# A change to a kernel

A Trainium2 kernel in raw Bass. Each change is traced through the code before it is run; then its result is given, and at the end why.

## The inputs

From the reference program:

~~~python
D_MODEL = 1024
BATCH = 1
SEQ = 1024
DEPTH = 2
HEAD_DIM = 64
GRID_W = 64
RMS_EPS = 1e-6
NEG = -1e30
A_HEADS = 8
B_HEADS = 8
DILATED_BRANCHES = ((128, 1), (512, 4), (2048, 16))
WIN_BLOCK = 128
NA_ROWS = 8
NA_COLS = 16
C_HEADS = 16
Q_LORA = 384
KV_LORA = 128
QK_NOPE = 64
QK_ROPE = 32
V_DIM = 64
ROPE_THETA = 10000.0
Q_BLOCK = 128
T5_BUCKETS = 32
T5_MAX_DIST = 1024
T5_HEADS = max(A_HEADS, C_HEADS)
D_FF = -(-8 * D_MODEL // (3 * 256)) * 256
N_EVEN = (DEPTH + 1) // 2
N_ODD = DEPTH // 2
kernel_name = "hybrid_dilated_natten_mla_encoder"
_drawn_inputs = setup_inputs
def setup_inputs(seed: int = 0) -> dict:
    key = jax.random.key(seed)
    ks = jax.random.split(key, 20)
    f32 = jnp.float32
    def w(k, shape, fan_in):
        return jax.random.normal(k, shape, f32) * (fan_in ** -0.5)
    def gain(k, shape):
        return 1.0 + 0.01 * jax.random.normal(k, shape, f32)
    mix_a_b = (A_HEADS + B_HEADS) * HEAD_DIM
    return {
        "x": jax.random.normal(ks[0], (BATCH, SEQ, D_MODEL), f32),
        "t5_table": 0.1 * jax.random.normal(ks[1], (T5_BUCKETS, T5_HEADS), f32),
        "attn_norm": gain(ks[2], (DEPTH, D_MODEL)),
        "ffn_norm": gain(ks[3], (DEPTH, D_MODEL)),
        "even_w_in": w(ks[4], (N_EVEN, D_MODEL, 3 * mix_a_b), D_MODEL),
        "na_rpb": 0.1 * jax.random.normal(ks[5], (N_EVEN, B_HEADS, 2 * NA_ROWS - 1, 2 * NA_COLS - 1), f32),
        "even_w_out": w(ks[6], (N_EVEN, mix_a_b, D_MODEL), mix_a_b),
        "odd_w_in": w(ks[7], (N_ODD, D_MODEL, Q_LORA + KV_LORA + QK_ROPE), D_MODEL),
        "mla_q_norm": gain(ks[8], (N_ODD, Q_LORA)),
        "mla_w_uq": w(ks[9], (N_ODD, Q_LORA, C_HEADS * (QK_NOPE + QK_ROPE)), Q_LORA),
        "mla_kv_norm": gain(ks[10], (N_ODD, KV_LORA)),
        "mla_w_uk": w(ks[11], (N_ODD, KV_LORA, C_HEADS * QK_NOPE), KV_LORA),
        "mla_w_uv": w(ks[12], (N_ODD, KV_LORA, C_HEADS * V_DIM), KV_LORA),
        "odd_w_out": w(ks[13], (N_ODD, C_HEADS * V_DIM, D_MODEL), C_HEADS * V_DIM),
        "ffn_w_gate": w(ks[14], (DEPTH, D_MODEL, D_FF), D_MODEL),
        "ffn_w_up": w(ks[15], (DEPTH, D_MODEL, D_FF), D_MODEL),
        "ffn_w_down": w(ks[16], (DEPTH, D_FF, D_MODEL), D_FF),
        "final_norm": gain(ks[17], (D_MODEL,)),
    }
def setup_inputs(seed=0):
    import zlib
    import numpy as np
    out = dict(_drawn_inputs(seed))
    spreads = {}
    factors = {'t5_table': 4.676,
     'attn_norm': 8.0,
     'ffn_norm': 5.646,
     'na_rpb': 4.706,
     'mla_q_norm': 8.0,
     'mla_kv_norm': 8.0,
     'final_norm': 5.748}
    for name, (base, spread) in spreads.items():
        noise = np.random.default_rng([zlib.crc32(name.encode()), seed]).standard_normal(out[name].shape)
        drawn = base * np.exp(spread * noise) if base else spread * noise
        out[name] = __import__('jax').numpy.asarray(drawn.astype(out[name].dtype))
    for name, factor in factors.items():
        out[name] = (out[name] * factor).astype(out[name].dtype)
    return out
~~~

## The kernel

This version passes the check below. Parts that the changes do not touch are left out, as marked.

~~~python
from contextlib import ExitStack
import concourse.bass as bass
from concourse import mybir
F32 = mybir.dt.float32
F32R = mybir.dt.float32r
ALU = mybir.AluOpType
ACT = mybir.ActivationFunctionType
P = 128
SEQ = 1024
DM = 1024
KT = DM // P
HALF = SEQ // 2
QB = SEQ // P
# ... lines 14 to 18 left out
QT, KVT, ROPE = 3, 1, 32
# ... lines 20 to 28 left out
NSTEP = 2 * QB
PAIRS = 8
# ... lines 31 to 37 left out
ONEHOT, T5E, VREL, PADT = 0, 2 * SEQ, 4 * SEQ, 6 * SEQ
# ... lines 39 to 41 left out
BLOCKS = {"gate": (4, 5, 0, 1), "up": (0, 1, 2, 3), "down": (2, 3, 4, 5)}
# ... lines 43 to 51 left out
def a_window(i):
    return 0, SEQ, (QB - 1 - i) * P
def times(n, d):
    return {k: n * v for k, v in d.items()}
NORM = {"sq": 16, "sqm": 12, "ms": 2, "turn": 2, "sr": 2, "inv": 2, "rr": 2}
NORM_F = {"sq": 16, "sqm": 14, "ms": 2, "turn": 2, "sr": 2, "inv": 2, "rr": 2, "nt": 16, "cp": 16, "tt": 16, "nh": 32, "nl": 32}
# ... lines 58 to 63 left out
PROJ = {"st0": 8, "st1": 8, "whi": 16, "ws": 16, "sc": 16, "xa": 16,
        "xr0": 2, "xr1": 3, "xr2": 3, "ol0": 3, "ol1": 3, "ol2": 1, "ol3": 1, "eh": 7, "el": 7, "nh": 1, "nl": 1}
LOOP = {"sb0": 2, "sb1": 2, "sb2": 2, "sb3": 2, "sb4": 2, "sb5": 2, "whi": UNITS, "ws": UNITS, "sm": 8, "pu": 14,
        "post": 14, "pc": 2, "sl": 4, "pr": 4, "ah": 4, "al": 4, "dn": 16, "xa": 16}
FFN = times(NFF - 1, LOOP)
for _k, _v in (("sb0", 3), ("sb1", 3), ("sb2", 4), ("sb3", 4), ("sb4", 3), ("sb5", 3), ("whi", 20), ("ws", 20),
               ("pu", 16), ("sl", 4), ("pr", 4), ("ah", 4), ("al", 4), ("dn", 16), ("xa", 16)):
# ... lines 71 to 77 stand in the diff
    ("ffn_0", FFN),
    ("norm_a1", {**NORM, "nh": 16, "nl": 16, "pk": 1}),
    ("latent", {"lw0": 1, "lw1": 1, "lw2": 1, "lw3": 1, "lw4": 1, "whi": 5, "ws": 5, "lt": 10, "raw": 10, "sq": 8,
                "sqm": 4, "ms": 4, "turn": 4, "sr": 4, "inv": 4, "rr": 4, "nt": 8, "nh": 8, "nl": 8, "cs": 5, "rp": 8, "kr_hi": 2,
# ... lines 82 to 98 left out
def at(phase, sem, n, it=0, per=0):
    unit = 16 if sem in DMAS else 1
    v = (BASE[phase].get(sem, 0) + n) * unit
    assert v > 0
    return v if per == 0 else it * (per * unit) + v
def filler_even(t):
    pair, x = (t - 5) // NSTEP + 1, (t - 5) % NSTEP
# ... lines 106 to 114 left out
def filler_c(t):
    pair, x = t // NSTEP + 1, t % NSTEP
# ... lines 117 to 125 left out
    return 6 * PAIRS + 8 * pair + (ORDER_C if pair else FIRST_ORDER_C).index(n) + 1
def left_c(pair, n):
    return 4 * PAIRS + 4 * pair + PLAIN_C.index(n) + 1
# ... lines 129 to 135 stand in the diff
def flipped(ap):
    return ap.rearrange("p (b c) -> p b c", c=P)[:, :, ::-1]
def blocks(ap):
    return ap.rearrange("p (b c) -> p b c", c=P)
def build(nc, x, t5, gains, w_even, rpb, w_even_out, w_odd, w_uq, w_uk, w_uv, w_odd_out, w_gate, w_up,
          w_down, eye, flip, onehot, cos, sin, mask_b, out):
    ctx = ExitStack()
    with ctx:
        def sb(name, shape, dt):
            return ctx.enter_context(nc.sbuf_tensor(name, shape, dt))
        xT = sb("xT", [P, KT * SEQ], F32)
        row = sb("row", [P, SEQ], F32)
        rstd = sb("rstd", [P, SEQ], F32)
        eye_t = sb("eye_t", [P, P], F32)
        flip_t = sb("flip_t", [P, P], F32)
        ones = sb("ones", [P, P], F32)
        gain = sb("gain", [P, 44], F32)
        eps = sb("eps", [P, 1], F32)
# ... lines 154 to 156 left out
        with ExitStack() as shared:
            def sh(name, shape, dt):
                return shared.enter_context(nc.sbuf_tensor(name, shape, dt))
# ... lines 160 to 178 left out
        pt = sb("pt", [P, 6 * SEQ], F32R)
# ... lines 180 to 190 left out
        psS = [ctx.enter_context(nc.psum_tensor(f"psS{b}", [P, SEQ], F32)) for b in range(2)]
        psD_all = ctx.enter_context(nc.psum_tensor("psD", [P, 4 * HALF], F32))
        psD = [psD_all[:, b * HALF:(b + 1) * HALF] for b in range(4)]
        psT, ps_o, ps_p = psD[0:2], psD[2], psD[3]
# ... lines 195 to 204 left out
        def gated(f, h):
            return (row, rstd)[f][:, h * HALF:(h + 1) * HALF]
# ... lines 207 to 217 left out
        heads = nc.dram_tensor("heads", (DM, SEQ), F32, kind="Internal").ap()
        rel_a = nc.dram_tensor("rel_a", (8, REL), F32, kind="Internal").ap()
        rel_c = nc.dram_tensor("rel_c", (16, REL), F32, kind="Internal").ap()
# ... lines 221 to 229 stand in the diff
                                  for j in range(1, KT)]
        def plain(eng):
            eng.sem_inc(S["passed"], 1)
        def wslot(w, s):
            return W[:, w, s, :] if w < 2 else kq[:, s, :]
        def even_w(pair, c, s):
            return pt[:, s * SEQ:(s + 1) * SEQ] if pair == 0 and c == 2 else W[:, (3 * pair + c) % 2, s, :]
# ... lines 237 to 240 left out
        def column_bank(q):
            if q == 0:
                return psD[3]
            b = (q - 1) % 4 if q < KT else q % 2
            return psS[b // 2][:, b % 2 * HALF:(b % 2 + 1) * HALF]
# ... lines 246 to 255 left out
        def c_buffer(pair, n):
            if pair == 0 and n < 3:
                o = (SEQ, TB_0 + TW, 2 * SEQ)[n]
                return xT[:, o:o + SEQ].rearrange("p (s t) -> p s t", s=2).bitcast(F32R), "ev2"
            if pair == 0 and n == 3:
                return hT[:, :, QT, 0:HALF], "ev2"
            if n in FIRST_C or pair == 0:
# ... lines 263 to 277 stand in the diff
            return times_r[B11][:, d, s, :]
        def square_place(h, j):
            if j == 0:
                return rstd[:, h * HALF:(h + 1) * HALF]
            return sums[:, h, :] if j == KT - 1 else mid[:, j % 4, :]
        root_last = (psS[1][:, HALF:SEQ], psD[0])
        def turned_row(h):
            return row[:, h * HALF:(h + 1) * HALF]
        def first_of_32(a):
            return a[:, ::32]
        def latent_w(c, s):
            if c == 4:
                return kq[:, 8, s * KT * ROPE:(s + 1) * KT * ROPE]
            return (W[:, 1, s, :], pt[:, (2 + s) * SEQ:(3 + s) * SEQ], kq[:, 4 + s, :], kq[:, 6 + s, :])[c]
# ... lines 292 to 305 left out
        def _(sp):
            def load_x(j):
                sp.dma_start(xin[:, j, :], x[:, j * SEQ:(j + 1) * SEQ]).then_inc(S[f"xl{j}"], 16)
            def tables():
                sp.wait_ge(S["rpb_in"], 16)
                sp.dma_start(offs[:, :], xT[0:120, PADT:PADT + PADW]).then_inc(S["scr"], 16)
                sp.wait_ge(S["tc"], at("load", "tc", 2))
                sp.dma_start(rel_a[:, :], xT[0:8, VREL:VREL + REL]).then_inc(S["scr"], 16)
# ... lines 314 to 354 left out
            def drain_loads(ph, t0, step, w, src, done):
                if step == 2:
                    if t0:
                        sp.wait_ge(S["r_rot"], 2 * PAIRS)
                    sp.wait_ge(S["prod"], done)
                    for q in range(2):
                        column_weights(ph, w, q)
                    early_heads(ph, t0, (0, 1, 2, 3, 4, 5), ("scored", t0 + TILES - 2 * QB))
                if step == 9:
                    early_heads(ph, t0, (6,), ("scored", t0 + TILES - QB))
                    sp.wait_ge(S["biased"], t0 + TILES - QB)
                    if t0 == 0:
                        sp.wait_ge(S["b_tab"], 2 * QB)
                    early_x(ph, src, 0, (7, 3))
                if step == 11:
                    column_weights(ph, w, 2)
                if step == 13:
                    column_weights(ph, w, 3)
# ... lines 373 to 383 stand in the diff
                    rows = slice(e * HD, (e + 1) * HD)
                    if c == 0:
                        for d in range(2):
                            sp.dma_start(kh[d * HD:(d + 1) * HD, cols].bitcast(F32), b[rows, 0, :].bitcast(F32)).then_inc(sem, 16)
                            sp.dma_start(kl[d * HD:(d + 1) * HD, cols].bitcast(F32), b[rows, 1, :].bitcast(F32)).then_inc(sem, 16)
                    else:
                        sp.dma_start(q[0:HD, cols].bitcast(F32), b[rows, 0, :].bitcast(F32)).then_inc(sem, 16)
                        sp.dma_start(q[HD:P, cols].bitcast(F32), b[rows, 1, :].bitcast(F32)).then_inc(sem, 16)
# ... lines 392 to 396 left out
                load_x(j)
            even_weights(2)
            tables()
# ... lines 400 to 407 stand in the diff
            for t in range(TILES + 6):
                pair, step = t // NSTEP, t % NSTEP
                if t >= 6 and t % 2 == 0:
                    store_head(0, (t - 6) // 2)
                if t and filler_even(t - 1) and filler_even(t - 1)[2] and filler_even(t - 1)[1] < 4:
                    move_even(*filler_even(t - 1)[0:2])
# ... lines 414 to 425 left out
                if t >= (PAIRS - 1) * NSTEP:
                    drain_loads("proj_0", 0, t - (PAIRS - 1) * NSTEP, w_even_out, x, 6 * PAIRS)
# ... lines 428 to 491 left out
            def move_c(pair, n, first=None):
                kind, h = n // 2, n % 2
                cols = slice(h * HALF, (h + 1) * HALF)
                b, sem = c_buffer(pair, n)
# ... lines 496 to 499 left out
                for e in range(2) if first is None else (first,):
                    sem = S[("ev4" if n in (3, 5) else "ev3") if pair == 0 and e == 0 else c_buffer(pair, n)[1]]
# ... lines 502 to 560 left out
        def _(pool):
# ... lines 562 to 676 left out
            def column_of_latents(n):
                c = SPLIT_C[n]
                b, cols = (0, 2, 4, 2, 0)[n], KT * (P if c < 4 else ROPE)
# ... lines 680 to 742 left out
        def _(pe):
            def h_of(s, k, h):
                return hT[:, s, k, h * HALF:(h + 1) * HALF]
            def mean_of_part(ph, part, to):
                h = 1 - part
                if part:
                    pe.wait_ge(S["sr"], at(ph, "sr", 1))
                pe.wait_ge(S["sqm"], at(ph, "sqm", 6 * (part + 1)))
# ... lines 751 to 762 stand in the diff
                    pe.wait_ge(S["biased"], t0 + t - 1)
                q0 = t % QB * P
                ops = operands(t // QB)
                for c in range(0, nk, HALF):
                    w = min(HALF, nk - c)
                    for n, (q, k) in enumerate(ops):
                        mm = pe.matmul(psS[t % 2][:, c:c + w], q[:, q0:q0 + P], k[:, k0 + c:k0 + c + w],
                                       start=n == 0, stop=n == len(ops) - 1)
                mm.then_inc(S["scored"], 1)
            def turn_scores(t0, t, window):
# ... lines 773 to 775 left out
                for b, (j0, j1) in enumerate(((0, cut), (cut, nt))):
                    if t:
                        pe.wait_ge(S["p_lo"], 2 * (t0 + t - 1) + b + 1)
                    for j in range(j0, j1):
                        mm = pe.transpose(psT[b][:, (j - j0) * P:(j - j0 + 1) * P], score(t)[:, j * P:(j + 1) * P],
                                          flip_t[:, :])
                    mm.then_inc(S["turned"], 1)
            def values(t0, g, window):
# ... lines 784 to 792 left out
                for j in range(nk // P):
                    for s in range(2):
                        mm = pe.matmul(blocks(ps_o[:, 0:256]), vv[:, k0 // P + j, g // 4 % 2, :],
                                       PT[:, s, j, units, :], start=n == 0, stop=n == 2 * nk // P - 1)
                        n += 1
                mm.then_inc(S["pv"], 1)
            def turn_v(t0, pair, h):
                n = t0 // 8 + 2 * pair + h
                pe.wait_ge(S["v_row"], n + 1)
                if h:
                    pe.wait_ge(S["v_lo"], n)
                elif pair:
                    pe.wait_ge(S["v_row"], n + 2)
                for j in range(4):
                    o = h * HALF + j * P
                    mm = pe.transpose(ps_p[:, j * P:(j + 1) * P], row[:, o:o + P], eye_t[:, :])
                mm.then_inc(S["v_turn"], 1)
            def even_product(pair, n, part):
                c, h = n // 2, n % 2
                if part == 0:
                    pe.wait_ge(S["ws"], at("even", "ws", 2 * (3 * pair + c) + 2))
                    if pair:
                        if n == 0:
                            pe.wait_ge(S["v_lo"], 2 * pair)
                        elif n < 5:
# ... lines 818 to 825 stand in the diff
                    pe.matmul(o, hi[:, w], h_of(0, k, h), start=k == 0, stop=False)
                    pe.matmul(o, hi[:, w], h_of(1, k, h), start=False, stop=False)
                    mm = pe.matmul(o, lo[:, w], h_of(0, k, h), start=False, stop=k == KT - 1)
                if part:
                    mm.then_inc(S["prod"], 1)
# ... lines 831 to 833 left out
            def column(ph, t0, q, k0, k1):
                h, o = q // KT, column_bank(q)
                if k0 == 0:
# ... lines 837 to 839 left out
                    elif q < 5:
                        pe.wait_ge(S["biased"], t0 + TILES - (q < 3))
                    elif q < KT:
# ... lines 843 to 845 left out
                for k in range(k0, k1):
                    if q == 0 and k < EARLY:
                        pe.wait_ge(S["el"], at(ph, "el", k + 1))
                    if q == 0 and k == EARLY:
                        pe.wait_ge(S["nl"], at(ph, "nl", 1))
                    w = slice(k * P, (k + 1) * P)
                    pe.matmul(o, column_w(q, 0)[:, w], h_of(0, k, h), start=k == 0, stop=False)
                    pe.matmul(o, column_w(q, 0)[:, w], h_of(1, k, h), start=False, stop=False)
                    mm = pe.matmul(o, column_w(q, 1)[:, w], h_of(0, k, h), start=False, stop=k == KT - 1)
                if k1 == KT:
                    mm.then_inc(S["sc"], 1)
# ... lines 857 to 859 left out
            def first_quarter(c, k):
                if c == 0:
                    pe.wait_ge(S["nl"], at("norm_a0", "nl", k + 1))
                if k == 0:
                    pe.wait_ge(S["ws"], at("even", "ws", 2 * c + 2))
                w, hi, lo = slice(k * P, (k + 1) * P), even_w(0, c, 0), even_w(0, c, 1)
                for h in range(2):
                    o = even_bank(0, 2 * c + h)
                    pe.matmul(o, hi[:, w], h_of(0, k, h), start=k == 0, stop=False)
                    pe.matmul(o, hi[:, w], h_of(1, k, h), start=False, stop=False)
# ... lines 870 to 908 stand in the diff
                    turn_v(0, pair, step - 2)
                if filler_even(t):
                    for part in range(2):
                        even_product(*filler_even(t)[0:2], part)
# ... lines 913 to 920 left out
            def mean_of_half(norm, h):
                pe.wait_ge(S["sqm"], at(norm, "sqm", 7 * (h + 1)))
                if h:
                    pe.wait_ge(S["turn"], at(norm, "turn", 1))
                pe.matmul(psD[3], ones[:, :], rstd[:, h * HALF:(h + 1) * HALF], start=True, stop=True)\
                    .then_inc(S["ms"], 1)
            def first_step(ph, norm):
                pe.wait_ge(S["nl"], at(norm, "nl", 8))
                for u in range(16):
# ... lines 930 to 932 left out
                    if kh == 0:
                        if h == 0 and i == 2:
                            pe.wait_ge(S["xa"], at(norm, "xa", 0))
                        if h == 1:
                            sem = "pr" if i % 2 else "sl"
                            pe.wait_ge(S[sem], at(ph, sem, (2 if i == 1 else 1) if i % 2 else i // 2 + 1))
                    for k in range(KT // 2):
                        if u in (8, 9):
                            pe.wait_ge(S["nl"], at(norm, "nl", 8 + 4 * kh + k + 1))
                        mm = multiply(first_banks[part][e], u, k, plain_operand(4 * kh, h), kh == 0, kh == 1)
                    mm.then_inc(S["pu"], 1)
# ... lines 944 to 951 left out
            def matrix(ph, part, it, o, post, pc, freed, norm=None):
                for n, b in enumerate(TIMES):
                    pe.wait_ge(S["ws"], at(ph, "ws", o + n + 1, it, UNITS))
                    if n in freed:
                        sem, count, per = freed[n]
# ... lines 957 to 963 left out
                    for k in range(KT // 2):
                        mm = multiply(bank(part, n), o + n, k, b)
                    mm.then_inc(S["pu"], 1)
            def down(ph, it, o):
                pe.wait_ge(S["al"], at(ph, "al", 4, it, 4))
                for d in range(4):
                    pe.wait_ge(S["ws"], at(ph, "ws", o + d + 1, it, UNITS))
                    for n in range(4 * d, 4 * d + 4):
                        pe.wait_ge(S["xa"], at(ph, "xa", n - 1, it, 16))
                        c = slice(n % 2 * HALF, (n % 2 + 1) * HALF)
                        for f in range(2):
# ... lines 975 to 978 left out
                            mm = pe.matmul(psD[2 + n % 2], lo, act[:, f, 0, c], start=False, stop=f == 1)
# ... lines 980 to 986 left out
            def last_down(ph, norm=None):
                pe.wait_ge(S["sl"], at(ph, "sl", 8, NFF - 2, 4))
                pe.wait_ge(S["xa"], at(ph, "xa", 0, NFF - 1, 16))
                for n in range(2 * KT):
# ... lines 991 to 998 left out
                    for f in range(2):
# ... lines 1000 to 1003 left out
                        mm = pe.matmul(o, lo, act[:, f, 0, c], start=False, stop=f == 1)
# ... lines 1005 to 1011 left out
            def latent_group(g):
# ... lines 1013 to 1023 left out
                for k in range(KT):
# ... lines 1025 to 1029 left out
                    mm = pe.matmul(o, latent_w(c, 1)[:, w], h_of(0, k, h), start=False, stop=k == KT - 1)
# ... lines 1031 to 1052 left out
            def c_product(pair, n):
# ... lines 1054 to 1083 left out
                for i, k in enumerate(ks):
# ... lines 1085 to 1088 left out
                    mm = pe.matmul(o, lo, latent_of(0, k, h), start=False, stop=i == len(ks) - 1)
# ... lines 1090 to 1098 left out
            for t in range(-1, TILES + 3):
# ... lines 1100 to 1105 left out
                if t + 1 < TILES:
                    nxt = (t + 1) // NSTEP
# ... lines 1108 to 1145 left out
        def _(sc):
# ... lines 1147 to 1160 left out
            def narrow_root(ph, n, of, tiles=KT):
                sc.wait_ge(S["turn"], at(ph, "turn", n + 1))
                r = first_of_32(of)
                sc.activation(r, r, ACT.Sqrt, bias=eps[:, 0:1], scale=1.0 / (tiles * P)).then_inc(S["sr"], 1)
# ... lines 1165 to 1172 left out
            def keep_tile(ph, j, h):
                sc.wait_ge(S["nt"], at(ph, "nt", KT * h + j + 1))
                sc.activation(kept_row(j, h), psD[j % 2], ACT.Copy).then_inc(S["cp"], 1)
                sc.activation(times_r[plain_operand(j, h)][:, j % 4, HI, :], psD[j % 2], ACT.Copy).then_inc(S["nh"], 1)
            def keep_sums_hi(ph, k):
                for n, (i, b) in enumerate(((T1, psD[0]), (T2, psD[1]), (T4, psD[3]))):
                    sc.wait_ge(S["tt"], at(ph, "tt", 4 * k + (2, 4, 4)[n]))
                    sc.activation(times_r[i][:, k, HI, :], b, ACT.Copy).then_inc(S["nh"], 1)
            def keep_last_hi(ph, ff):
                sc.wait_ge(S["pu"], at(ff, "pu", 15))
                for k in range(KT // 2):
                    sc.activation(times_r[T3][:, k, HI, :], mid[:, k, :], ACT.Copy).then_inc(S["nh"], 1)
            sc.wait_ge(S["setup"], 5)
            sc.dma_start(gain[:, :], gains[:, :]).then_inc(S["gains_in"], 16)
            sc.dma_start(xT[0:33, ONEHOT:ONEHOT + REL], onehot[:, :]).then_inc(S["toh"], 16)
            sc.dma_start(xT[0:32, T5E:T5E + 8], t5[:, 0:8]).then_inc(S["toh"], 16)
            sc.dma_start(xT[0:32, T5E + 32:T5E + 48], t5[:, :]).then_inc(S["toh"], 16)
            sc.dma_start(xT[0:120, PADT + 48:PADT + 79], rpb[:, :]).then_inc(S["rpb_in"], 16)
            sc.dma_start(flip_t[:, :], flip[:, :]).then_inc(S["const"], 16)
            sc.dma_start(eye_t[:, :], eye[:, :]).then_inc(S["const"], 16)
            sc.wait_ge(S["gains_in"], 16)
            for j in range(KT):
                sc.wait_ge(S[f"xl{j}"], 16)
                sc.activation(hT[:, 0, j, :], xin[:, j, :], ACT.Copy, scale=gain[:, j:j + 1]).then_inc(S["nh"], 1)
# ... lines 1197 to 1206 stand in the diff
                sc.activation(s, s, ACT.Exp, bias=mneg[:, t % 4:t % 4 + 1], scale=-1.0,
                              accum_out=den[:, t % 4:t % 4 + 1]).then_inc(S["exped"], 1)
            def keep_p_hi(t0, t, window):
                nt = window(t)[1] // P
# ... lines 1211 to 1216 stand in the diff
                        .then_inc(S["p_hi"], 1)
            def keep_o_lo(t0, g):
                sc.wait_ge(S["pv"], t0 // 2 + g + 1)
                if g:
                    sc.wait_ge(S["o_sum"], t0 // 2 + g)
                sc.activation(o_lo[:, :], ps_o[HD:P, 0:256], ACT.Copy).then_inc(S["o_lo"], 1)
            def keep_v_row(t0, pair, h, bank):
# ... lines 1224 to 1226 left out
                sc.activation(row[:, h * HALF:(h + 1) * HALF], bank, ACT.Copy).then_inc(S["v_row"], 1)
            def keep_v_hi(t0, pair, h):
# ... lines 1229 to 1232 left out
                sc.activation(vv[:, 4 * h:4 * h + 4, :, 0:HD],
                              ps_p[:, :].rearrange("p (k e d) -> p k e d", k=4, e=2), ACT.Copy).then_inc(S["v_hi"], 1)
            def even_evict(pair, n):
# ... lines 1236 to 1243 stand in the diff
                else:
                    sc.activation(flipped(to), blocks(o), ACT.Copy, scale=HD ** -0.5).then_inc(S["ev_hi"], 1)
            def head_hi(ph, j):
                sem, n = ("ol0", 3) if j < 3 else ("ol1", 3) if j < 6 else ("ol2", 1)
                sc.wait_ge(S[sem], at(ph, sem, n))
                sc.activation(hT[:, 0, j, :], hT[:, 1, j, :].bitcast(F32), ACT.Copy).then_inc(S["eh"], 1)
            for n in range(4):
                even_evict(0, n)
            for t in range(TILES + 5):
                pair, step = t // NSTEP, t % NSTEP
# ... lines 1254 to 1265 left out
            def last_head(ph, t0, src):
# ... lines 1267 to 1274 left out
                sc.activation(hT[:, 0, j, :], hT[:, 1, j, :].bitcast(F32), ACT.Copy).then_inc(S["nh"], 1)
            def copy_first(ph, part, it, o, post):
                sc.wait_ge(S["pu"], at(ph, "pu", o + 1, it, 14))
                sc.wait_ge(S["post"], at(ph, "post", post - 16, it, 14))
                sc.activation(m_1, bank(part, 0), ACT.Copy).then_inc(S["pc"], 1)
# ... lines 1280 to 1349 left out
            def latent_hi(u):
                c, h = UNIT_C[u]
                sc.wait_ge(S["nt"], at("latent", "nt", u + 1))
                sc.activation(latent_of(0, c, h), latent_temps[u], ACT.Copy).then_inc(S["nh"], 1)
            def key_rotary_hi(h):
                c = slice(h * HALF, (h + 1) * HALF)
                sc.wait_ge(S["rp"], at("latent", "rp", 4 * (h + 1)))
                sc.activation(latent_ops(0)[2][HD:UQ, c], psS[0][0:ROPE, c], ACT.Copy).then_inc(S["kr_hi"], 1)
# ... lines 1358 to 1372 left out
            def c_evict(pair, n):
                kind, h, o = n // 2, n % 2, c_bank(pair, n)
                if kind == 1:
                    sc.wait_ge(S["r_rot"], 2 * pair + h + 1)
                else:
                    sc.wait_ge(S["prod"], done_c(pair, n))
                if kind == 3:
                    sc.wait_ge(S["ev1"], 16 * landed_c(pair + 1)[1])
                    keep_v_row(TILES, pair, h, o)
                    return
                to, sem = c_buffer(pair, n)
                to = to[:, 0, :]
                if pair:
# ... lines 1386 to 1392 stand in the diff
                    sc.activation(flipped(to), blocks(rstd[:, h * HALF:(h + 1) * HALF]), ACT.Copy)\
                        .then_inc(S["ev_hi"], 1)
                else:
                    sc.activation(flipped(to), blocks(o), ACT.Copy, scale=C_SCALE).then_inc(S["ev_hi"], 1)
            sc.wait_ge(S["pk"], at("norm_a1", "pk", 1))
            sc.wait_ge(S["nl"], at("norm_a1", "nl", 16))
            for n in (0, 1):
                c_evict(0, n)
            narrow_root("latent", 3, turned_latents(3), QT)
# ... lines 1402 to 1405 left out
            for t in range(TILES + 5):
                pair, step = t // NSTEP, t % NSTEP
# ... lines 1408 to 1427 left out
            for n in range(2 * KT):
                squares_of_last("last", "ffn_1", n)
                if n == 11:
                    narrow_root("last", 0, turned_row(1))
            narrow_root("last", 1, turned_row(0))
        @block.vector
        def _(ve):
            def add_squares(j):
                ve.wait_ge(S["a_sq"], j + 1)
                if j > 1:
                    ve.wait_ge(S["a_add"], j - 1)
                ve.tensor_tensor(rstd[:, :], rstd[:, :], squares[j], ALU.add).then_inc(S["a_add"], 1)
            def first_lo(j):
                ve.wait_ge(S["nh"], at("norm_a0", "nh", j + 1))
                ve.scalar_tensor_tensor(hT[:, 1, j, :], xin[:, j, :], gain[:, j:j + 1], hT[:, 0, j, :].bitcast(F32),
                                        ALU.mult, ALU.subtract).then_inc(S["nl"], 1)
            ve.wait_ge(S["gains_in"], 16)
            for j in range(KT):
# ... lines 1446 to 1461 stand in the diff
                if j > 1:
                    ve.wait_ge(S["sqm"], at(ph, "sqm", 7 * h + j - 1))
                ve.tensor_tensor(acc, acc, sums[:, j % 2, :], ALU.add).then_inc(S["sqm"], 1)
            def turn_means(ph, n, src, to):
                ve.wait_ge(S["ms"], at(ph, "ms", n + 1))
                ve.transpose(to, src).then_inc(S["turn"], 1)
            def narrow_reciprocal(ph, n, of, to):
                r = first_of_32(of)
                ve.wait_ge(S["sr"], at(ph, "sr", n + 1))
                ve.reciprocal(r, r).then_inc(S["inv"], 1)
                ve.wait_ge(S["inv"], at(ph, "inv", n + 1))
                ve.transpose(to.rearrange("p (b c) -> p b c", c=32),
                             r.rearrange("p (b c) -> p b c", c=1).broadcast_to([P, HALF // 32, 32]))\
                    .then_inc(S["rr"], 1)
                ve.wait_ge(S["rr"], at(ph, "rr", n + 1))
            def reciprocal_half(ph, h):
                r = rstd[:, h * HALF:(h + 1) * HALF]
                turn_means(ph, h, psD[3], r)
                narrow_reciprocal(ph, h, r, psD[2])
            def scaled_half(ph, j, h, g):
                u = KT * h + j
                if j >= 2:
                    ve.wait_ge(S["nl"], at(ph, "nl", u - 1))
                ve.scalar_tensor_tensor(psD[j % 2], x3[:, j, h * HALF:(h + 1) * HALF], gain[:, g + j:g + j + 1], psD[2],
                                        ALU.mult, ALU.mult).then_inc(S["nt"], 1)
            def tile_lo(ph, j, h):
                i = plain_operand(j, h)
                ve.wait_ge(S["nh"], at(ph, "nh", KT * h + j + 1))
                ve.tensor_tensor(times_r[i][:, j % 4, LO, :], psD[j % 2], times_r[i][:, j % 4, HI, :].bitcast(F32),
                                 ALU.subtract).then_inc(S["nl"], 1)
# ... lines 1492 to 1507 left out
            def last_lo(ph):
                for k in range(KT // 2):
                    ve.wait_ge(S["nh"], at(ph, "nh", 29 + k))
                    ve.tensor_tensor(times_r[T3][:, k, LO, :], mid[:, k, :], times_r[T3][:, k, HI, :].bitcast(F32),
                                     ALU.subtract).then_inc(S["nl"], 1)
# ... lines 1513 to 1523 left out
            def norm_and_first_step(ph, ff, g):
# ... lines 1525 to 1541 left out
                act_lo_first(ff, 2)
                last_lo(ph)
                weight_sums(ff, "gate", 0, 0, (3, 4), None, 16, (2, 3))
# ... lines 1545 to 1551 stand in the diff
                if t % QB == 0 and wide:
                    n = h // 2 + 1 + (4 if t0 else 0)
                    ve.wait_ge(S[f"tb{h % 2}"], 16 * n)
# ... lines 1555 to 1557 left out
                ve.tensor_tensor_reduce(score(t)[:, 0:nk], psS[t % 2][:, 0:nk], table(h)[:, off:off + nk], -1.0, BIG,
                                        ALU.add, ALU.min, mneg[:, t % 4:t % 4 + 1]).then_inc(S["biased"], 1)
            def reciprocals(t0, t):
# ... lines 1561 to 1563 left out
                ve.reciprocal(rden[:, t % 4:t % 4 + 1], den[:, t % 4:t % 4 + 1]).then_inc(S["recip"], 1)
# ... lines 1565 to 1576 left out
            def keep_v_lo(t0, pair, h):
                ve.wait_ge(S["v_hi"], t0 // 8 + 2 * pair + h + 1)
                v = vv[:, 4 * h:4 * h + 4, :, :]
                ve.tensor_tensor(v[:, :, :, HD:P], ps_p[:, :].rearrange("p (k e d) -> p k e d", k=4, e=2),
                                 v[:, :, :, 0:HD].bitcast(F32), ALU.subtract).then_inc(S["v_lo"], 1)
            def even_evict(pair, n):
                c, h = n // 2, n % 2
                o, b = even_bank(pair, n), split_buf(pair, n)
                ve.wait_ge(S["ev_hi"], kept_even(pair, n))
                if c == 0:
                    ve.tensor_tensor(b[:, 1, :], o, b[:, 0, :].bitcast(F32), ALU.subtract).then_inc(S["ev_lo"], 1)
                else:
                    ve.scalar_tensor_tensor(flipped(b[:, 1, :]), blocks(o), HD ** -0.5,
                                            flipped(b[:, 0, :]).bitcast(F32), ALU.mult, ALU.subtract)\
                        .then_inc(S["ev_lo"], 1)
            def even_root(pair, n):
                h, o = n % 2, even_bank(pair, n)
                cols = slice(h * HALF, (h + 1) * HALF)
                ve.wait_ge(S["prod"], done_even(pair, n))
# ... lines 1596 to 1603 stand in the diff
                rows = "p (r c) -> p r c"
                off = xT[:, OFF_B:OFF_B + NROW * GRID]
                if part == 0:
                    ve.wait_ge(S["mask_in"], 16)
                    ve.wait_ge(S["offs_in"], 32 * (h - QB + 1))
# ... lines 1609 to 1611 left out
                else:
                    r = slice(ROWS_B[0] * GRID, ROWS_B[1] * GRID)
# ... lines 1614 to 1616 left out
                    if h < QB + 2:
                        ve.wait_ge(S["b_row"], 2 * (h - QB + 1))
                    ve.wait_ge(S["b_tab"], 2 * (h - QB + 1))
            for n in range(2):
                even_root(0, n)
            for n in range(2):
                even_evict(0, n)
            for n in range(2, 4):
# ... lines 1625 to 1638 stand in the diff
                    keep_p_lo(0, t - 2, window_even)
                if t and filler_even(t - 1) and filler_even(t - 1)[1] < 4:
                    even_evict(*filler_even(t - 1)[0:2])
# ... lines 1642 to 1649 left out
            def proj(ph, nf, g):
                j = EARLY
                ve.wait_ge(S["nh"], at(ph, "nh", 1))
                ve.tensor_tensor(hT[:, 1, j, :], hT[:, 1, j, :].bitcast(F32), hT[:, 0, j, :].bitcast(F32),
                                 ALU.subtract).then_inc(S["nl"], 1)
# ... lines 1655 to 1674 left out
            def weight_sums(ph, part, it, q, counts, before, o, which):
                a11, a21, a12, a22 = (block_t[:, n, :] for n in BLOCKS[part])
                s1, s2 = sums[:, 0, :], sums[:, 1, :]
                for n in which:
                    for j in ((1, 3), (0,), (), (2,))[n]:
                        sem = f"sb{BLOCKS[part][j]}"
# ... lines 1681 to 1848 left out
            def c_evict(pair, n):
                kind, h, o = n // 2, n % 2, c_bank(pair, n)
                if kind == 1:
                    cols = slice(h * HALF, (h + 1) * HALF)
# ... lines 1853 to 1861 left out
                    ve.tensor_tensor(b[:, 1, :], o, b[:, 0, :].bitcast(F32), ALU.subtract).then_inc(S["ev_lo"], 1)
                else:
                    ve.scalar_tensor_tensor(flipped(b[:, 1, :]), blocks(o), C_SCALE,
                                            flipped(b[:, 0, :]).bitcast(F32), ALU.mult, ALU.subtract)\
                        .then_inc(S["ev_lo"], 1)
# ... lines 1867 to 1891 left out
            def scaled_last(part, j):
                c = slice((1 - part) * HALF, (2 - part) * HALF)
                ve.scalar_tensor_tensor(x3[:, j, c], x3[:, j, c], gain[:, 32 + j:33 + j], root_last[1 - part],
                                        ALU.mult, ALU.mult).then_inc(S["nt"], 1)
            for n in range(2 * KT):
                last_sum("ffn_1", n)
                if n == 11:
                    turn_means("last", 0, psD[1], turned_row(1))
                if n == 13:
# ... lines 1901 to 1912 stand in the diff
    eye = np.eye(P, dtype=np.float32)
    rel = np.arange(REL) - (SEQ - 1)
# ... lines 1915 to 1963 left out
~~~

## The check

Each version is built for the chip and then run in the instruction-level simulator with its race detector on. The run must end, and the outputs must be finite and agree with the reference within bounds. A version can fail by a data race, a semaphore race, a deadlock, NaN or inf, wrong values, a read of memory that it has not written, or a refusal by the build. The simulator fills memory that was never written with NaN and refuses most reads of bytes that still belong to an earlier tile.

## Change 1, to the kernel above

~~~diff
--- before.py
+++ after.py
@@ -71,7 +71,7 @@
     FFN[_k] += _v
 PHASES = [
     ("load", {"tv": 1, "tc": 2}),
-    ("norm_a0", {"sr": 2, "rr": 2, "nh": 8, "nl": 8}),
+    ("norm_a0", {"ms": 2, "turn": 2, "sr": 2, "inv": 2, "rr": 2, "nh": 8, "nl": 8}),
     ("even", {"st0": 12, "st1": 12, "whi": 48, "ws": 48}),
     ("proj_0", PROJ),
     ("norm_f0", NORM_F),
@@ -129,7 +129,8 @@
 def kept_c(pair, n):
     return 4 * PAIRS + 6 * pair + (ORDER_C if pair else (0, 1, 2, 4, 3, 5)).index(n) + 1
 def landed_c(pair):
-    return (12 * PAIRS + 12 * (pair - 1) + 4, 12 * PAIRS + 12 * (pair - 1)) if pair else (12 * PAIRS, 12 * PAIRS)
+    moved = 12 * (PAIRS - 1)
+    return (moved + 12 * (pair - 1) + 4, moved + 12 * (pair - 1)) if pair else (moved, moved)
 def free_c(pair, n):
     return 16 * (landed_c(pair)[n not in FIRST_C]
                  + 4 * ((FIRST_C if n in FIRST_C else PLAIN_C[0:2] + (5,)).index(n)))
@@ -221,9 +222,9 @@
         offs = nc.dram_tensor("offs", (8 * 15, PADW), F32, kind="Internal").ap()
         names = sorted({k for _, d in PHASES for k in d}
                        | {"scored", "biased", "exped", "recip", "normed", "turned", "p_hi", "p_lo", "pv", "o_lo", "o_sum",
-                          "od0", "od1", "prod", "ev_hi", "ev_lo", "ev0", "ev1", "r_rot", "r_lo", "kr_in", "kr0", "ev2", "ev3", "ev4", "v_row",
+                          "od0", "od1", "prod", "ev_hi", "ev_lo", "ev0", "ev1", "m_kq", "m_q1", "m_e1", "r_rot", "r_lo", "kr_in", "kr0", "ev2", "ev3", "ev4", "v_row",
                           "v_turn", "v_hi", "v_lo", "tb0", "tb1", "offs_in", "mask_in", "b_tab", "b_row", "e_m"}
-                       | {"const", "gains_in", "setup", "passed", "scr", "toh", "rpb_in", "a_sq", "a_add", "a_ms"}
+                       | {"const", "gains_in", "setup", "passed", "scr", "toh", "rpb_in", "a_sq", "a_add"}
                        | {f"xl{j}" for j in range(KT)})
         S = {k: ctx.enter_context(nc.semaphore("s_" + k)) for k in names}
         squares = [rstd[:, :]] + [(split_x[:, :, :].rearrange("p s t -> p (s t)").bitcast(F32), row[:, :])[j % 2]
@@ -263,15 +264,17 @@
                 return split_x[:, :, :], "ev0"
             return row2, "ev1"
         def split_buf(pair, n):
-            if pair == 0 and n == 2:
-                return xT[:, SEQ:2 * SEQ].rearrange("p (s t) -> p s t", s=2).bitcast(F32R)
+            if pair == 0 and n:
+                return pt[:, (1 + n) * SEQ:(2 + n) * SEQ].rearrange("p (s t) -> p s t", s=2)
             return row2 if n in (1, 3) else split_x[:, :, :]
         def window_even(t):
             return a_window(t % QB) if t < TILES // 2 else b_window(t % QB)
         def window_c(t):
             return a_window(t % QB)
         def even_bank(pair, n):
-            return psD[(0, 1, 2, 3, 0, 1)[n]] if pair == 0 else ps_p
+            if pair:
+                return ps_p
+            return psD[n] if n < 4 else psS[1][:, (n - 4) * HALF:(n - 3) * HALF]
         def c_bank(pair, n):
             return ps_p if pair else first_c_banks[n]
         def last_unit(d, s):
@@ -373,11 +376,12 @@
                 if step == NSTEP + 1:
                     sp.wait_ge(S["biased"], t0 + TILES)
                     early_x(ph, src, 1, (4, 5, 6))
-            def move_even(pair, n):
+            def move_even(pair, n, heads_of=(0, 1)):
                 c, h = n // 2, n % 2
-                cols, b, sem = slice(h * HALF, (h + 1) * HALF), split_buf(pair, n), S[f"ev{n % 2}"]
+                cols, b = slice(h * HALF, (h + 1) * HALF), split_buf(pair, n)
+                sem = S[f"ev{n % 2}" if pair else "m_e1" if heads_of == (1,) else "m_kq" if n < 3 else "m_q1"]
                 sp.wait_ge(S["ev_lo"], kept_even(pair, n))
-                for e in range(2):
+                for e in heads_of:
                     q, kh, kl = even_ops(2 * pair + e)
                     if 2 * pair + e >= 3:
                         sp.wait_ge(S["scored"], QB * (2 * pair + e - 2))
@@ -400,8 +404,9 @@
             sp.dma_start(mask_t[:, :, :], mask_b.rearrange("p (r c) -> p r c", c=GRID)).then_inc(S["mask_in"], 16)
             sp.wait_ge(S["scr"], 48)
             rel_table(rel_a, 0, 0, 0)
-            for n in range(4):
-                move_even(0, n)
+            for e in range(2):
+                for n in range(4):
+                    move_even(0, n, (e,))
             rel_table(rel_a, 0, 1, 1)
             even_weights(3)
             even_weights(4)
@@ -751,12 +756,6 @@
                 pe.wait_ge(S["sq"], at(ph, "sq", KT * (part + 1)))
                 pe.matmul(to, ones[:, :], square_place(h, 0), start=True, stop=False)
                 pe.matmul(to, ones[:, :], square_place(h, KT - 1), start=False, stop=True).then_inc(S["ms"], 1)
-            pe.wait_ge(S["toh"], 48)
-            pe.wait_ge(S["setup"], 5)
-            for c in range(4):
-                mm = pe.matmul(psS[c // 2][0:48, (c % 2) * HALF:(c % 2 + 1) * HALF], xT[0:33, T5E:T5E + 48],
-                               xT[0:33, ONEHOT + c * HALF:ONEHOT + (c + 1) * HALF], start=True, stop=True)
-            mm.then_inc(S["tv"], 1)
             def scores(t0, t, window, operands):
                 k0, nk, _ = window(t)
                 if t >= 2:
@@ -818,8 +817,6 @@
                             pe.wait_ge(S["ev_lo"], 4 * pair + n)
                         else:
                             pe.wait_ge(S["v_row"], 2 * pair + 1)
-                    else:
-                        pe.wait_ge(S["ev_lo"], n - 3)
                 o, hi, lo = even_bank(pair, n), even_w(pair, c, 0), even_w(pair, c, 1)
                 for k in range(4 * part, 4 * part + 4):
                     w = slice(k * P, (k + 1) * P)
@@ -870,39 +867,51 @@
                     mm = pe.matmul(o, lo[:, w], h_of(0, k, h), start=False, stop=k == KT - 1)
                     if k == KT - 1:
                         mm.then_inc(S["prod"], 1)
+            def first_tables():
+                pe.wait_ge(S["toh"], 48)
+                pe.wait_ge(S["setup"], 5)
+                for c in range(4):
+                    mm = pe.matmul(psS[c // 2][0:48, (c % 2) * HALF:(c % 2 + 1) * HALF], xT[0:33, T5E:T5E + 48],
+                                   xT[0:33, ONEHOT + c * HALF:ONEHOT + (c + 1) * HALF], start=True, stop=True)
+                mm.then_inc(S["tv"], 1)
             for k in range(KT + 1):
                 if k < KT:
                     first_quarter(0, k)
                 if k:
                     first_quarter(1, k - 1)
-                if k == KT - 1:
-                    pe.wait_ge(S["tc"], at("load", "tc", 2))
-                    pe.wait_ge(S["a_add"], KT - 1)
-                    for h in range(2):
-                        pe.matmul(psS[0][:, h * HALF:(h + 1) * HALF], ones[:, :], rstd[:, h * HALF:(h + 1) * HALF],
-                                  start=True, stop=True).then_inc(S["a_ms"], 1)
+                if k == 3:
+                    first_tables()
+            pe.wait_ge(S["tc"], at("load", "tc", 2))
+            pe.wait_ge(S["a_add"], KT - 1)
+            pe.wait_ge(S["setup"], 5)
+            for h in range(2):
+                pe.matmul(psS[0][:, h * HALF:(h + 1) * HALF], ones[:, :], rstd[:, h * HALF:(h + 1) * HALF],
+                          start=True, stop=True).then_inc(S["ms"], 1)
             pe.wait_ge(S["const"], 32)
-            for part in range(2):
-                even_product(0, 4, part)
+            for n in (4, 5):
+                even_product(0, n, 0)
+                even_product(0, n, 1)
             for t in range(-1, TILES + 3):
                 pair, step = t // NSTEP, t % NSTEP
                 if 2 <= t < TILES + 2:
                     turn_scores(0, t - 2, window_even)
                 if t + 1 < TILES:
                     nxt = (t + 1) // NSTEP
-                    if (t + 1) % NSTEP == 0:
-                        pe.wait_ge(S["ev0"], 16 * 12 * (nxt + 1))
-                        pe.wait_ge(S["ev1"], 16 * (12 * nxt + 8))
+                    if t < 0:
+                        pe.wait_ge(S["turn"], at("norm_a0", "turn", 2))
+                        pe.wait_ge(S["m_kq"], 16 * 10)
+                    elif t == 0:
+                        pe.wait_ge(S["v_row"], 2)
+                    elif t + 1 == 4:
+                        pe.wait_ge(S["m_q1"], 16 * 2)
+                    elif t + 1 == QB:
+                        pe.wait_ge(S["m_e1"], 16 * 12)
+                    elif (t + 1) % NSTEP == 0:
+                        pe.wait_ge(S["ev0"], 16 * 12 * nxt)
+                        pe.wait_ge(S["ev1"], 16 * (12 * nxt - 4))
                     elif (t + 1) % NSTEP == 4:
-                        pe.wait_ge(S["ev1"], 16 * 12 * (nxt + 1))
-                    if t < 0:
-                        pe.wait_ge(S["sr"], at("norm_a0", "sr", 2))
+                        pe.wait_ge(S["ev1"], 16 * 12 * nxt)
                     scores(0, t + 1, window_even, even_operands)
-                if t == 0:
-                    for part in range(2):
-                        even_product(0, 5, part)
-                if t == 1:
-                    pe.wait_ge(S["v_row"], 2)
                 if t >= 4 and t % 2 == 0:
                     values(0, (t - 4) // 2, window_even)
                 if step in (2, 3) and 0 <= pair < PAIRS:
@@ -1197,10 +1206,13 @@
                 if j >= 3:
                     sc.wait_ge(S["a_add"], j - 2)
                 sc.activation(squares[j], xin[:, j, :], ACT.Square).then_inc(S["a_sq"], 1)
+                if j == 5:
+                    sc.wait_ge(S["tv"], 1)
+                    for b in range(2):
+                        sc.activation(xT[0:48, VREL + b * SEQ:VREL + (b + 1) * SEQ], psS[b][0:48, :], ACT.Copy)\
+                            .then_inc(S["tc"], 1)
             for h in range(2):
-                sc.wait_ge(S["a_ms"], h + 1)
-                sc.activation(rstd[:, h * HALF:(h + 1) * HALF], psS[0][:, h * HALF:(h + 1) * HALF], ACT.Sqrt,
-                              bias=eps[:, 0:1], scale=1.0 / DM).then_inc(S["sr"], 1)
+                narrow_root("norm_a0", h, turned_row(h))
             def exp_scores(t0, t, window):
                 sc.wait_ge(S["biased"], t0 + t + 1)
                 s = score(t)[:, 0:window(t)[1]]
@@ -1211,6 +1223,10 @@
                 cut = (nt + 1) // 2
                 if t >= 3:
                     sc.wait_ge(S["pv"], t0 // 2 + (t - 3) // 2 + 1)
+                elif t0 == 0 and t == 0:
+                    sc.wait_ge(S["m_kq"], 16 * 10)
+                    sc.wait_ge(S["m_q1"], 16 * 2)
+                    sc.wait_ge(S["m_e1"], 16 * 12)
                 for b, (j0, j1) in enumerate(((0, cut), (cut, nt))):
                     sc.wait_ge(S["turned"], 2 * (t0 + t) + b + 1)
                     sc.activation(PT[:, 0, j0:j1, t % 3, :], blocks(psT[b][:, 0:(j1 - j0) * P]), ACT.Copy)\
@@ -1236,8 +1252,8 @@
                 c, h = n // 2, n % 2
                 o = even_bank(pair, n)
                 sc.wait_ge(S["e_m"], kept_even(pair, n))
-                if pair or n != 2:
-                    sc.wait_ge(S[f"ev{h}"], 16 * (12 * pair + (8 if c else 0)))
+                if pair > 1 or pair and c:
+                    sc.wait_ge(S[f"ev{h}"], 16 * (12 * (pair - 1) + (8 if c else 0)))
                 to = split_buf(pair, n)[:, 0, :]
                 if c == 0:
                     sc.activation(to, o, ACT.Copy).then_inc(S["ev_hi"], 1)
@@ -1386,7 +1402,7 @@
                     sc.wait_ge(S[sem], free_c(pair, n))
                 elif n == 5:
                     sc.wait_ge(S["ev3"], 16 * 8)
-                    sc.wait_ge(S["ev0"], 16 * (12 * PAIRS + 2))
+                    sc.wait_ge(S["ev0"], 16 * (12 * (PAIRS - 1) + 2))
                 if kind == 0:
                     sc.activation(to, o, ACT.Copy).then_inc(S["ev_hi"], 1)
                 elif kind == 1:
@@ -1446,16 +1462,6 @@
                 first_lo(j)
                 if j:
                     add_squares(j)
-                if j == 2:
-                    ve.wait_ge(S["tv"], 1)
-                    for b in range(2):
-                        ve.tensor_copy(xT[0:48, VREL + b * SEQ:VREL + (b + 1) * SEQ], psS[b][0:48, :])\
-                            .then_inc(S["tc"], 1)
-            def reciprocal(ph, n, h):
-                ve.wait_ge(S["sr"], at(ph, "sr", n + 1))
-                r = rstd[:, h * HALF:(h + 1) * HALF]
-                ve.reciprocal(r, r).then_inc(S["rr"], 1)
-                ve.wait_ge(S["rr"], at(ph, "rr", n + 1))
             def add_half(ph, j, h):
                 acc = rstd[:, h * HALF:(h + 1) * HALF]
                 ve.wait_ge(S["sq"], at(ph, "sq", KT * h + j + 1))
@@ -1545,7 +1551,9 @@
                 gate_first(ff, 3)
                 act_lo_first(ff, 3)
             for h in range(2):
-                reciprocal("norm_a0", h, h)
+                turn_means("norm_a0", h, psS[0][:, h * HALF:(h + 1) * HALF], turned_row(h))
+            for h in range(2):
+                narrow_reciprocal("norm_a0", h, turned_row(h), rstd[:, h * HALF:(h + 1) * HALF])
             def bias_scores(t0, t, window, wide):
                 _, nk, off = window(t)
                 h = t // QB
@@ -1596,8 +1604,8 @@
                 if n < 4:
                     ve.tensor_tensor(o, o, rstd[:, cols], ALU.mult).then_inc(S["e_m"], 1)
                     return
-                ve.wait_ge(S["ev1"], 16 * 12 * (pair + 1))
                 if pair:
+                    ve.wait_ge(S["ev1"], 16 * 12 * pair)
                     ve.wait_ge(S["v_turn"], 2 * pair + h - 1)
                 ve.tensor_tensor(row[:, cols], o, rstd[:, cols], ALU.mult).then_inc(S["v_row"], 1)
             def build_b(h, part):
@@ -1625,14 +1633,14 @@
                 even_root(0, n)
             for n in range(2, 4):
                 even_evict(0, n)
+            for n in (4, 5):
+                even_root(0, n)
             for t in range(TILES + 5):
                 pair, step = t // NSTEP, t % NSTEP
                 if step in (3, 4) and pair < PAIRS:
                     keep_v_lo(0, pair, step - 3)
                 if t < TILES:
                     bias_scores(0, t, window_even, t < TILES // 2)
-                if t < 2:
-                    even_root(0, 4 + t)
                 if t and filler_even(t - 1):
                     even_root(*filler_even(t - 1)[0:2])
                 if 2 <= t < TILES + 2:
@@ -1901,12 +1909,12 @@
                     narrow_reciprocal("last", 0, turned_row(1), root_last[1])
                 if n >= 14:
                     scaled_last(0, n - 14)
-            scaled_last(0, 2)
+            for j in range(2, 6):
+                scaled_last(0, j)
             turn_means("last", 1, psD[1], turned_row(0))
-            scaled_last(0, 3)
+            scaled_last(0, 6)
             narrow_reciprocal("last", 1, turned_row(0), root_last[0])
-            for j in range(4, KT):
-                scaled_last(0, j)
+            scaled_last(0, 7)
             for j in range(KT):
                 scaled_last(1, j)
 def shape_tables(np):
~~~

### Trace

1. Hunks in order.
   - `PHASES` "norm_a0" gains ms, turn and inv counts.
   - `landed_c` is rebased from 96 to 84 moves.
   - Semaphores m_kq, m_q1 and m_e1 are added, and a_ms is dropped.
   - `split_buf` for pair 0, n=1..3 goes to pt.
   - `even_bank` for pair 0, n=4,5 goes to psS[1].
   - `move_even` can take one head, and the pair 0 moves run head by head.
   - The table matmuls move into `first_tables` after k==3.
   - The `ev_lo` wait in `even_product` goes, and PE's preamble and score waits change.
   - The tc copies go from VectorE to ScalarE.
   - The row norm uses narrow_root and narrow_reciprocal.
   - `keep_p_hi` gains waits, and `even_evict` and `c_evict` waits are rebased.
   - The V rows of pair 0 come before VectorE's loop.
   - The last `scaled_last` calls are reordered.

2. Do the norm_a0 counts match the increments? PE's two `.then_inc(S["ms"], 1)` give 2. `turn_means` runs for h=0,1 and gives 2. narrow_root gives sr 2, and narrow_reciprocal gives inv 2 and rr 2. The phase lists 2 of each, so later BASE values stay consistent. No printed line still uses a_ms.

3. Does the narrow norm give the same values? `ones` times rstd puts the column sum on every partition. The 32x32 block transpose leaves 32 distinct sums down the first column of each block, and `of[:, ::32]` takes those 16 columns. Sqrt uses scale 1/(8*128)=1/1024 with eps. After the reciprocal, the broadcast transpose rebuilds full rows in rstd. The output half is 512 wide, 16 blocks of 32, and fits. rstd is overwritten only after both turns, hence after both ms matmuls have read it.

4. Does `row` collide? It held squares. PE's ms waits for `a_add` 7, and seven adds run (j=1..7), so every square has been read before the turn writes row. ScalarE roots row after turn, and VectorE reads it after sr. `even_root(0, 4)` then overwrites row, after the rr wait that ends the last transpose. This closes.

5. Can the start deadlock? ScalarE at j==5 waits tv after posting nh 6 and a_sq 6. PE reaches `first_tables` after first_quarter(0,3), needing nl 4, which needs only nh 4 and VectorE's adds up to a_sq 4. ScalarE's Square 5 needs a_add 3, which VectorE supplies. The ws waits for c=0,1 depend on weight code that is partly left out, and no printed line ties them to tc. PE then waits tc 2, which follows the copies. SP's `tables()` also waits tc 2 from its new producer. No cycle appears.

6. psS banks: tables occupy psS[0] and psS[1] until tc 2, and PE takes that wait before ms writes psS[0] and products 4 and 5 write psS[1]. Scores for tile 0 reuse psS[0] after `turn` 2. Scores for tile 1 (t==0) reuse psS[1] after `v_row` 2, which follows both even_root reads. Products 4 and 5 sit in separate 2 KiB halves, so VectorE reading one while PE writes the other touches different banks; the Trainium skill's PSUM page makes collisions a matter of bank and quadrant.

7. The removed `ev_lo` waits protected psD[0] and psD[1]. Is the reuse by `turn_scores` still ordered? Tile 0's scores wait `m_kq` 160, and those moves follow kept_even for n=0,1,2, so psD[0..2] are evicted. psD[3] (n=3) is reused by `turn_v` at t=2, which waits v_row. VectorE issues even_evict(0,3), which itself waits ev_hi, before even_root(0,4) on its strict FIFO, so v_row and later `biased` follow the read. This closes.

8. Move counts for pair 0. Head 0: n=0,1 give 4 each and n=2 gives 2, total 10 on m_kq; n=3 gives 2 on m_q1. Head 1: 4+4+2+2=12 on m_e1. The waits 16*10, 16*2 and 16*12 are the full totals, so a mix of completions cannot satisfy them early. The DMA page's warning about several transfers sharing a semaphore is met by that.
   - Tiles 0..3 of head 0 read Q columns 0..511 (n=2) and all K (n=0,1).
   - Tile 4 starts Q column 512 and waits m_q1.
   - Tile 8 starts head 1 and waits m_e1.

9. pt slots: weights c=2 take columns 0..2047. n=1 takes 2048..3071, n=2 takes 3072..4095 and n=3 takes 4096..5119, all inside 6144 and disjoint. Does `PT` overwrite them while DMAs read? `keep_p_hi` at t==0 waits all three m semaphores before its first write, and p_lo follows p_hi. The c=2 weights were consumed by products 4 and 5, which PE issued before any turned scores. Could that wait hang? The moves need only ev_lo, whose four evictions precede VectorE's tile loop. The dtype is F32R, as the other split buffers are used.

10. Later pairs: pair 1 puts 8 then 4 on each of ev0 and ev1, so pair nxt ends at 12*nxt, and n=1 of it ends at 12*nxt-4, as the scores wait. even_evict(1,0) and (1,1) take no ev wait. Is split_x still being read by pair 0's moves? ScalarE waited m_kq and m_e1 in keep_p_hi(0), and pair 1's fillers begin at t=5, after the first PT write in the loop's tile order, the exact call line being left out. n=2 of pair 1 waits 8. For pair 7, c=1, the wait is 80 of 84. The total is 84, matching `moved`, and the explicit `12 * PAIRS + 2` was rebased to 86. Unprinted ev waits cannot be checked.

11. even_root for pair>=1 and n=4,5 waits ev1 16*12*pair, the whole of that pair's moves on ev1.

12. Last hunk: scaled_last(0,2..7) keeps its nt order. `turn_means("last", 1)` merely comes after four more of them. narrow_reciprocal writes psS[1]'s upper half while scaled_last(0,·) reads psD[0]. ScalarE's second root waits only turn, so no cycle arises.

13. Weighing: every removed wait has a replacement path and the new counts agree with their increments. The riskiest new access is the split data parked in pt, read by DMAs until the probabilities reuse it; the three waits in `keep_p_hi` close it. The remaining doubt is in unprinted ev0/ev1 waits and buffer aliases. The forecast is a pass.

Verdict before the run: it passes the check (chance of passing: 79 in 100).

### Result

The version passed the check. It also gave the right result on a Trainium2 chip.

## Why change 1 passed

A near version failed with a semaphore race:

~~~text
SemaphoreRace: PE (I-3553) waits for semaphore $114 s_ev0 >= 96, which can be met by SP (I-73) (incremented it to 16), SP (I-74) (incremented it to 32), SP (I-75) (incremented it to 48), SP (I-76) (incremented it to 64), SP (I-83) (incremented it to 80), SP (I-84) (incremented it to 96) and also by SP (I-75) (incremented it to 48), SP (I-76) (incremented it to 64), SP (I-83) (incremented it to 80), SP (I-84) (incremented it to 96), SP (I-89) (incremented it to 112), SP (I-90) (incremented it to 128): on hardware the wait may pass after either.
~~~

From that version to this one (the hunks that bear on the fault; 5 others are left out):

~~~diff
--- before.py
+++ after.py
@@ -222,5 +223,5 @@
         names = sorted({k for _, d in PHASES for k in d}
                        | {"scored", "biased", "exped", "recip", "normed", "turned", "p_hi", "p_lo", "pv", "o_lo", "o_sum",
-                          "od0", "od1", "prod", "ev_hi", "ev_lo", "ev0", "ev1", "r_rot", "r_lo", "kr_in", "kr0", "ev2", "ev3", "ev4", "v_row",
+                          "od0", "od1", "prod", "ev_hi", "ev_lo", "ev0", "ev1", "m_kq", "m_q1", "m_e1", "r_rot", "r_lo", "kr_in", "kr0", "ev2", "ev3", "ev4", "v_row",
                           "v_turn", "v_hi", "v_lo", "tb0", "tb1", "offs_in", "mask_in", "b_tab", "b_row", "e_m"}
                        | {"const", "gains_in", "setup", "passed", "scr", "toh", "rpb_in", "a_sq", "a_add"}
@@ -378,5 +379,6 @@
             def move_even(pair, n, heads_of=(0, 1)):
                 c, h = n // 2, n % 2
-                cols, b, sem = slice(h * HALF, (h + 1) * HALF), split_buf(pair, n), S[f"ev{n % 2}"]
+                cols, b = slice(h * HALF, (h + 1) * HALF), split_buf(pair, n)
+                sem = S[f"ev{n % 2}" if pair else "m_e1" if heads_of == (1,) else "m_kq" if n < 3 else "m_q1"]
                 sp.wait_ge(S["ev_lo"], kept_even(pair, n))
                 for e in heads_of:
@@ -898,18 +900,16 @@
                     if t < 0:
                         pe.wait_ge(S["turn"], at("norm_a0", "turn", 2))
-                        pe.wait_ge(S["ev0"], 16 * 6)
-                        pe.wait_ge(S["ev1"], 16 * 4)
+                        pe.wait_ge(S["m_kq"], 16 * 10)
                     elif t == 0:
                         pe.wait_ge(S["v_row"], 2)
                     elif t + 1 == 4:
-                        pe.wait_ge(S["ev1"], 16 * 6)
+                        pe.wait_ge(S["m_q1"], 16 * 2)
                     elif t + 1 == QB:
-                        pe.wait_ge(S["ev0"], 16 * 12)
-                        pe.wait_ge(S["ev1"], 16 * 12)
+                        pe.wait_ge(S["m_e1"], 16 * 12)
                     elif (t + 1) % NSTEP == 0:
-                        pe.wait_ge(S["ev0"], 16 * 12 * (nxt + 1))
-                        pe.wait_ge(S["ev1"], 16 * (12 * nxt + 8))
+                        pe.wait_ge(S["ev0"], 16 * 12 * nxt)
+                        pe.wait_ge(S["ev1"], 16 * (12 * nxt - 4))
                     elif (t + 1) % NSTEP == 4:
-                        pe.wait_ge(S["ev1"], 16 * 12 * (nxt + 1))
+                        pe.wait_ge(S["ev1"], 16 * 12 * nxt)
                     scores(0, t + 1, window_even, even_operands)
                 if t >= 4 and t % 2 == 0:
~~~

The weak point is the head-by-head move order of pair 0. SP now issues all of head 0 (n=0..3) before head 1, while PE's first scores need only head 0's K and first Q half, a subset of the moves.

In the near version these moves shared `ev0` and `ev1`. Head 0 gives ev0 4 (n=0) plus 2 (n=2), and PE waited `16 * 6` = 96. Head 1's n=0 moves raise ev0 too, and nothing makes them wait for head 0's moves to land. The message says this: s_ev0 >= 96 can be met by I-73 to I-76, I-83 and I-84, or by a set that drops I-73 and I-74 and takes I-89 and I-90.

The passing line is `sem = S[f"ev{n % 2}" if pair else "m_e1" if heads_of == (1,) else "m_kq" if n < 3 else "m_q1"]`. Totals are 4+4+2 = 10, 2, and 4+4+2+2 = 12, and the waits `16 * 10`, `16 * 2`, `16 * 12` take each in full, so no later DMA can stand in for an earlier one. The rule is in the message and in the Trainium skill's DMA page, which warns about two DMAs in flight on one semaphore. Since pair 0 leaves ev0/ev1, later counts drop by 12, as `moved = 12 * (PAIRS - 1)` does.

The trace in hindsight. Step 8 decided it: totals 10, 2 and 12, each waited in full on its own semaphore.

Step 10 is right in "For pair 7, c=1, the wait is 80 of 84": `16 * (12 * (pair - 1) + (8 if c else 0))` gives 12*6+8 = 80 moves on one semaphore, and 84 is 12*7. Its "pair 1 puts 8 then 4 on each of ev0 and ev1" also recounts.

Two steps miscount, without effect on the forecast. Step 5 says that nl 4 needs the adds up to a_sq 4; `first_lo(3)` comes before `add_squares(3)`, so it needs them only up to a_sq 3. Step 12 says that `turn_means("last", 1)` comes after four more `scaled_last` calls; `scaled_last(0, 2)` already stood before it, so three more (j = 3, 4, 5) precede it. Steps 5 and 10 leaned on left-out lines: the weight code, the filler call and the unprinted ev waits. The simulator pass settles those doubts for its run; the reported correct chip result shows no harm there.

To carry over. When a change makes a consumer wait for only part of a stream of DMAs, check that each increment of that semaphore which the wait does not count is ordered after the wait or after the increments that it counts; otherwise a later DMA's increments can meet it.
